# A change to a kernel

A Trainium2 kernel in raw Bass. Each change is traced through the code before it is run; then its result is given, and at the end why.

## The inputs

From the reference program:

~~~python
D_MODEL = 1024
BATCH = 1
SEQ = 256
DEPTH = 2
A_HEADS = 4
A_KEY_DIM = 128
A_VAL_DIM = 128
A_KEY_WIDTH = A_HEADS * A_KEY_DIM
A_WIDTH = A_HEADS * A_VAL_DIM
HGRN_CHUNK = 64
B_WIDTH = D_MODEL - A_WIDTH
B_BLOCKS = 8
B_BLOCK_DIM = B_WIDTH // B_BLOCKS
B_CONV = 4
RG_C = 8.0
C_HEADS = 16
C_HEAD_DIM = D_MODEL // C_HEADS
Q_BLOCK = 128
D_FF = 2816
FFN_CONV = 3
EPS = 1e-6
N_EVEN = (DEPTH + 1) // 2
N_ODD = DEPTH // 2
EVEN_SIZES = (A_KEY_WIDTH, A_KEY_WIDTH, A_WIDTH, A_WIDTH, B_WIDTH, B_WIDTH)
EVEN_IN = sum(EVEN_SIZES)
ODD_SIZES = (D_MODEL, D_MODEL, D_MODEL, C_HEADS)
ODD_IN = sum(ODD_SIZES)
N_MIXERS = 2
N_EVEN_2 = (DEPTH + 1) // 2
N_ODD_2 = DEPTH // 2
MLA_HEADS = 16
QK_NOPE = 64
QK_ROPE = 32
V_DIM = 64
Q_LORA = 384
KV_LORA = 256
MLA_IN = Q_LORA + KV_LORA + QK_ROPE
ROPE_THETA = 10000.0
NEG_INF = -1e30
S5_GROUP = 16
S5_GROUPS = D_MODEL // S5_GROUP
S5_STATE = 64
DT_MIN = 0.001
DT_MAX = 0.1
N_EXPERTS = 8
TOP_K = 2
D_FF_EXPERT = 3584
def setup_inputs(seed=0):
    out = dict(first_inputs(seed))
    for name, value in second_inputs(seed + 1).items():
        if name != "x":
            out[name + "_2"] = value
    return out
def setup_inputs(seed=0):
    import zlib
    import numpy as np
    out = dict(_drawn_inputs(seed))
    spreads = {}
    factors = {'hgrn_lb_logits': 4.924,
     'rg_ba': 8.0,
     'rg_bx': 8.0,
     'ffn_conv_b': 3.364,
     'mix_norm_2': 2.893,
     'mla_q_norm_2': 8.0,
     'mla_kv_norm_2': 5.224,
     's5_lambda_re_2': 64.0,
     's5_lambda_im_2': 26.824,
     's5_log_dt_2': 39.2,
     's5_b_re_2': 59.384,
     's5_b_im_2': 50.248,
     's5_c_re_2': 29.936,
     's5_c_im_2': 51.24,
     'ffn_norm_2': 3.825}
    for name, (base, spread) in spreads.items():
        noise = np.random.default_rng([zlib.crc32(name.encode()), seed]).standard_normal(out[name].shape)
        drawn = base * np.exp(spread * noise) if base else spread * noise
        out[name] = __import__('jax').numpy.asarray(drawn.astype(out[name].dtype))
    for name, factor in factors.items():
        out[name] = (out[name] * factor).astype(out[name].dtype)
    return out
~~~

## The kernel

This version passes the check below. Parts that the changes do not touch are left out, as marked.

~~~python
from contextlib import ExitStack
import numpy as np
import concourse.bass as bass
from concourse import mybir
P = 128
T = 256
D = 1024
KD = D // P
HEADS = 16
HD = D // HEADS
ROPE = 32
EPS = 1e-6
# ... lines 13 to 28 left out
UNIT_TILES = 6
WORK = 4
# ... lines 31 to 47 left out
LINEAR = {
    "even_in": (24, 8), "even_out": (8, 8), "odd_qk": (16, 8), "odd_out": (8, 8),
    "mla_in": (6, 8), "mla_uq": (12, 3), "mla_uk": (8, 2), "mla_o": (8, 8),
    "s5_in": (8, 8), "s5_glu": (16, 8),
}
LINEAR_ORDER = list(LINEAR)
def phase_units(name):
    if name in LINEAR:
        tiles, k = LINEAR[name]
        per = UNIT_TILES if k == KD else tiles
# ... lines 58 to 63 left out
STREAM = ["even_in", "even_out", "ffn0", "odd_qk", "odd_v", "odd_out", "ffn1", "mla_in", "mla_uq",
          "mla_uk", "mla_uv", "mla_o", "ffn2", "s5_in", "s5_glu"]
# ... lines 66 to 72 left out
TILE0, _t = {}, 0
for _name in LINEAR_ORDER:
    TILE0[_name] = _t
# ... lines 76 to 117 left out
class Order:
    def __init__(self, eng, sem):
        self.eng, self.sem, self.n = eng, sem, 0
    def mark(self, instruction):
        instruction.then_inc(self.sem, 1)
        self.n += 1
        return self.n
    def wait(self, n=None):
        self.eng.wait_ge(self.sem, self.n if n is None else n)
def build_program(nc, a):
    ctx = ExitStack()
    with ctx:
        def sb(name, shape, dt=F32):
            return ctx.enter_context(nc.sbuf_tensor(name, shape, dt))
        def sem(name):
            return ctx.enter_context(nc.semaphore(name))
        slots = [sb(f"slot{i}", [P, SLOT]) for i in range(SLOTS)]
        xT = sb("xT", [P, KD, T])
        hT = sb("hT", [P, KD, T])
        sq = sb("sq", [P, KD, T])
        yT = sb("yT", [P, KD, T])
        mixT = sb("mixT", [P, KD, T])
        proj = sb("proj", [P, 20, T])
        vtok = sb("vtok", [P, 2, D])
        scr = sb("scr", [P, 38 * T])
        xbp = sb("xbp", [P, RG_TILES, T + 3])
        rgw = sb("rgw", [P, 2, RG_TILES, P])
        vec = sb("vec", [P, N_VEC])
        cst = sb("cst", [P, N_CST])
        wf = sb("wf", [P, KD, HEADS])
        wr = sb("wr", [P, KD, EXPERTS])
        ones = sb("ones", [P, P])
        rms = sb("rms", [P, T])
        rstd = sb("rstd", [P, T])
        stat = sb("stat", [P, HEADS, 9])
        tiny = sb("tiny", [P, 24, 8])
        idx = sb("idx", [P, 2, 8], mybir.dt.uint32)
        col = sb("col", [P, 32])
        crowded = sb("crowded", [P, 1], mybir.dt.int32)
        pos_i = sb("pos_i", [1, T], mybir.dt.int32)
        ident = cst[:, CST["ident"]:CST["ident"] + P]
        mask = cst[:, CST["mask"]:CST["mask"] + P]
        rot = cst[:, CST["rot"]:CST["rot"] + P]
        chunk_mask = cst[:, CST["chunk"]:CST["chunk"] + T]
        time_row = cst[:, CST["time"]:CST["time"] + T]
        before = cst[:, CST["before"]:CST["before"] + P]
        pair_row = cst[:, CST["pair"]:CST["pair"] + PAIRS]
        iota8 = cst[:, CST["iota8"]:CST["iota8"] + 8]
        def v(name, i, n=1):
            return vec[:, VEC[name] + i:VEC[name] + i + n]
        def part(start, tiles=1):
            return scr[:, start * T:(start + tiles) * T]
        ps = ctx.enter_context(nc.psum_tensor("ps", [P, 8, 512], F32))
        def acc(i):
# ... lines 172 to 177 stand in the diff
            return ps[:, 4 + k, (j % 2) * T:(j % 2) * T + T]
        def sum_of(name):
            return ps[:, 4, 0:T] if name in ("n3", "n7") else acc(0)
        def turned_chunk(g, c):
            return ps[:, g, c % 4 * P:c % 4 * P + P]
        def out_chunk(g, c):
            return ps[:, c // 4 * 2 + g, c % 4 * P:c % 4 * P + P]
        def tokens(n):
            return tok[:, n // 2, n % 2 * 512:n % 2 * 512 + 512]
        def y_sum(d):
            return ps[:, d // 5, d % 5 * CAP:d % 5 * CAP + CAP]
        def pair(f, k):
            return ps[:, 4 + f % 2 * 2 + k, 0:T]
        small_loaded = sem("small_loaded")
        x_loaded = sem("x_loaded")
        s5_loaded = sem("s5_loaded")
        slot_loaded = [sem(f"slot_loaded{i}") for i in range(SLOTS)]
        slot_free = sem("slot_free")
        cleared = sem("cleared")
        x_turned = sem("x_turned")
        x_ready = sem("x_ready")
        h_ready = sem("h_ready")
        y_scaled = sem("y_scaled")
        up_scaled = sem("up_scaled")
        sq_ready = sem("sq_ready")
        sum_ready = sem("sum_ready")
        presummed = sem("presummed")
        rms_ready = sem("rms_ready")
        rstd_ready = sem("rstd_ready")
        tile_ready = sem("tile_ready")
        tile_taken = sem("tile_taken")
        up_ready = sem("up_ready")
        gate_init = sem("gate_init")
        gate_conv = sem("gate_conv")
        gate_act = sem("gate_act")
        val_init = sem("val_init")
        conv_step = sem("conv_step")
        hid_ready = sem("hid_ready")
        acc_ready = sem("acc_ready")
        mix_ready = sem("mix_ready")
        act_own, dve_own = sem("act_own"), sem("dve_own")
        hg = {n: sem("hg_" + n) for n in (
            "forget", "logf", "bcum", "decay", "exps", "gated", "vturned", "vtaken", "scores",
            "scopied", "masked", "kturned", "ktaken", "upd", "state", "out", "outtaken", "total",
            "root", "lbdiff", "lbexp")}
        rg = {n: sem("rg_" + n) for n in (
            "softplus", "rate", "conv", "product", "gates", "decay", "square", "root")}
        at = {n: sem("at_" + n) for n in (
            "flog", "fscaled", "rcol", "rcoltaken", "fbias", "logsig", "c", "vtile", "vtaken", "scores", "max", "exp", "prob",
            "pturned", "eventaken", "oddtaken", "out", "posrow", "poscol", "reduced", "trig", "turned", "roped")}
        s5 = {n: sem("s5_" + n) for n in (
            "dt", "angle", "mag", "trig", "bbar", "bturned", "btaken", "steps", "turns", "phase", "sincos",
            "astep", "cstep", "kcopied", "kernel", "aturned", "ataken", "bu", "rotated", "turned", "sums", "state", "y", "ysum", "z")}
        rt = {n: sem("rt_" + n) for n in (
# ... lines 232 to 301 left out
        def _(sp):
# ... lines 303 to 308 left out
            for name in STREAM:
                sizes, u0, w = phase_units(name), UNIT0[name], a["w_" + name]
                def load(u, unit, name=name, sizes=sizes, w=w, u0=u0):
                    sp.wait_ge(slot_free, unit + u0 + 1)
# ... lines 313 to 333 left out
            for h in range(RING):
                for s in ring_slots[0:1 if h < 3 else 2]:
                    sp.wait_ge(slot_free, SLOTS + max(n for n in range(len(LOADED))
# ... lines 337 to 357 left out
                sp.dma_start(a["out"][g], proj[:, 0:8].rearrange("p a n -> p (a n)")[
                    :, g * D:(g + 1) * D]).then_inc(out_stored, 16)
            sp.wait_ge(out_stored, 32)
        @block.gpsimd
        def _(pool):
            pool.memset(ones[:, :], 1.0).then_inc(cleared, 1)
            pool.memset(xbp[:, :, 0:3], 0.0).then_inc(cleared, 1)
            pool.wait_ge(hg["scopied"], 2)
            pool.affine_select(out=sc, in_=sc, pattern=[[0, 16], [1, CHUNK]], base=0,
                               channel_multiplier=-1, compare_op=ALU.is_ge, fill=0.0
                               ).then_inc(hg["masked"], 1)
            def phase(q):
                if q >= 2:
                    pool.wait_ge(s5["state"], q - 1)
                pool.wait_ge(s5["steps"], 4 * (q + 1))
                pool.tensor_scalar(ss[q % 2], sv, ROUND, -ROUND, ALU.add, ALU.add
                                   ).then_inc(s5["turns"], 1)
                pool.wait_ge(s5["turns"], q + 1)
                pool.tensor_tensor(sv, sv, ss[q % 2], ALU.subtract).then_inc(s5["phase"], 1)
            def difference(q):
                pool.wait_ge(s5["turned"], q + 1)
                pool.tensor_tensor(sC[q % 2], sC[q % 2], sD[q % 2], ALU.subtract
                                   ).then_inc(s5["sums"], 1)
            phase(0)
            for q in range(KD):
                difference(q)
                if q + 1 < KD:
                    phase(q + 1)
        @block.scalar
        def _(act):
            own = Order(act, act_own)
            def squares(name, src, ready, first, at_=0):
                for c in range(dict(NORMS)[name]):
                    act.wait_ge(ready, first + c + 1)
                    act.activation(sq[:, at_ + c], src[:, c], ACT.Square).then_inc(sq_ready, 1)
            def root(name):
                n = NORM_NO[name]
                act.wait_ge(sum_ready, n + 1)
                if n:
                    act.wait_ge(rstd_ready, n)
                act.activation(rms[:, :], sum_of(name), ACT.Sqrt, bias=EPS,
                               scale=1.0 / (P * dict(NORMS)[name])).then_inc(rms_ready, 1)
            def pre_norm(name):
                squares(name, xT, x_ready, (X_VERSION[name] - 1) * KD)
                root(name)
            def late_norm(name, gain, i0, table=None):
                for c in range(KD):
                    act.wait_ge(x_ready, (X_VERSION[name] - 1) * KD + c + 1)
                    act.activation(hT[:, c], xT[:, c], ACT.Copy, scale=v(gain, i0 + c)
                                   ).then_inc(h_ready, 1)
                    act.activation(sq[:, c], xT[:, c], ACT.Square).then_inc(sq_ready, 1)
                root(name)
                if table:
                    act.activation(stat[:, 0, 0:1], ones[:, 0:1], table)
            def take(phase, i, dst, func=ACT.Copy, **kw):
# ... lines 413 to 418 stand in the diff
                for i in range(KD + 1):
                    if i < KD:
                        take(phase, i, yT[:, i])
                    if i:
                        act.wait_ge(tile_taken, TILE0[phase] + i)
                        act.activation(sq[:, i - 1], yT[:, i - 1], ACT.Square).then_inc(sq_ready, 1)
                root(name)
            def post_ffn_norm(no, name):
                for i in range(KD):
                    act.wait_ge(acc_ready, no * KD + i // 2 * 2 + 2)
                    act.activation(sq[:, i], acc(i), ACT.Square).then_inc(sq_ready, 1)
                root(name)
            def hgrn_rglru():
                def gates(j):
                    for k, (dst, bias) in enumerate(((gr_, "rg_ba"), (gi_, "rg_bx"))):
                        act.wait_ge(rg["product"], j // 2 * 4 + 4)
                        act.activation(dst[:, j], gate(j, k), ACT.Sigmoid, bias=v(bias, j)
                                       ).then_inc(rg["gates"], 1)
                def outputs(b):
                    act.wait_ge(hg["out"], b + 1)
                    act.activation(oo[:, b * 512:(b + 1) * 512], ps[:, 2 + b, :], ACT.Copy
                                   ).then_inc(hg["outtaken"], 1)
                    act.activation(sq[:, 2 * b:2 * b + 2].rearrange("p a n -> p (a n)"),
                                   ps[:, 2 + b, :], ACT.Square).then_inc(hg["outtaken"], 1)
                for i in range(4):
                    take("even_in", i, proj[:, 4 + i], ACT.Sigmoid)
                take("even_in", 4, proj[:, 8])
                act.wait_ge(hg["forget"], 4)
                act.activation(lf, proj[:, 4:8].rearrange("p a n -> p (a n)"), ACT.Ln
                               ).then_inc(hg["logf"], 1)
                take("even_in", 5, proj[:, 9])
                take("even_in", 6, proj[:, 10])
                act.wait_ge(hg["bcum"], 4)
                act.activation(eb, bc, ACT.Exp).then_inc(hg["exps"], 1)
                act.activation(en, bc, ACT.Exp, scale=-1.0).then_inc(hg["exps"], 1)
                take("even_in", 7, proj[:, 11])
                act.wait_ge(hg["decay"], 1)
                act.activation(ed, ed, ACT.Exp).then_inc(hg["exps"], 1)
                for i in range(8, 12):
                    take("even_in", i, xbp[:, i - 8, 3:3 + T])
                gates(0)
                gates(1)
                take("even_in", 12, proj[:, 0], ACT.Silu)
                gates(2)
                gates(3)
                act.wait_ge(rg["rate"], 2)
                act.wait_ge(rg["gates"], 2 * RG_TILES)
                for j in range(RG_TILES):
                    act.activation(rm[:, j], gr_[:, j], ACT.Tanh, scale=tiny[:, SP4, j:j + 1]
                                   ).then_inc(rg["decay"], 1)
                take("even_in", 13, proj[:, 1], ACT.Silu)
                take("even_in", 14, proj[:, 2], ACT.Silu)
                for j in range(RG_TILES):
                    act.activation(ra[:, j], gr_[:, j], ACT.Exp, scale=tiny[:, SP8, j:j + 1]
# ... lines 473 to 590 left out
            def mla():
                late_norm("m0", "mix_norm", 0)
                squares("mq", mraw, tile_taken, TILE0["mla_in"])
                squares("mkv", mraw[:, 3:5], tile_taken, TILE0["mla_in"] + 3, at_=3)
# ... lines 595 to 616 left out
            def s5_mixer():
# ... lines 618 to 653 left out
                for q in range(KD):
                    n = TILE0["s5_in"] + q
                    act.wait_ge(tile_ready, n + 1)
                    act.activation(split(proj[:, q]), whole(ps[:, 2 + n % 2, 0:T]), ACT.Copy
                                   ).then_inc(tile_taken, 1)
                    sincos(q)
                for q in range(KD):
                    act.wait_ge(s5["ysum"], q + 1)
                    act.activation(whole(hT[:, q]), split(sq[:, q]), ACT.Gelu_apprx_tanh
                                   ).then_inc(s5["z"], 1)
                for j in range(KD):
                    take("s5_glu", 2 * j, mixT[:, j])
                    take("s5_glu", 2 * j + 1, sq[:, j], ACT.Sigmoid)
# ... lines 667 to 693 left out
            def experts():
                act.wait_ge(mo["flag"], 1)
                with act.If(act.value_load(crowded[0:1, 0:1], min_val=0, max_val=1) == 1):
# ... lines 697 to 700 left out
                    for b in range(4):
                        act.wait_ge(rt["hturned"], b + 1)
                        for c in (2 * b, 2 * b + 1):
                            act.activation(hT[:, c], ps[:, 4 + b, c % 2 * T:c % 2 * T + T], ACT.Copy,
# ... lines 705 to 772 left out
        def _(pe):
            def need(phase, u):
                n = UNIT0[phase] + u
                pe.wait_ge(slot_loaded[n % SLOTS], LOADED[n])
                return slots[n % SLOTS]
# ... lines 778 to 794 left out
            def busy(products, bank):
                for _ in range(products):
                    pe.matmul(ps[:, bank, 0:T], ones[:, :], chunk_mask, start=True, stop=True,
                              skip_group_check=True)
            def linear(phase, src, ready, first, some=None, ring=WORK, bank0=4):
                tiles, k = LINEAR[phase]
                per = UNIT_TILES if k == KD else tiles
                for i in some or range(tiles):
                    n = TILE0[phase] + i
                    if i % per == 0 or some:
                        w = need(phase, i // per)
                    if n >= ring:
                        pe.wait_ge(tile_taken, n - ring + 1)
                    for c in range(k):
                        if i == 0:
                            pe.wait_ge(ready, first + c + 1)
                        o = ((i % per) * k + c) * P
                        m = pe.matmul(ps[:, bank0 + n % ring, 0:T], w[:, o:o + P], src[:, c],
                                      start=c == 0, stop=c == k - 1, skip_group_check=True)
                    m.then_inc(tile_ready, 1)
                    if i % per == per - 1 or i == tiles - 1:
                        pe.wait_ge(tile_ready, n + 1)
                        pe.sem_inc(slot_free, 1)
            def feed_forward(phase):
                n_ft = FFN[phase]
                def up(f, i):
# ... lines 821 to 825 left out
                    for k in range(2):
                        for c in range(KD):
                            o = ((k * FT_UNIT + half) * KD + c) * P
                            m = pe.matmul(pair(f, k), w[:, o:o + P], hT[:, c], start=c == 0,
                                          stop=c == KD - 1, skip_group_check=True)
                        m.then_inc(up_ready, 1)
                def down(f, i, first=False, last=False):
# ... lines 833 to 841 left out
                    if half == FT_UNIT - 1 and not last:
                        m.then_inc(slot_free, 1)
                w = need(phase, 0)
                if phase == "ffn2":
                    pe.wait_ge(tile_taken, TILE0["mla_o"] + KD)
                for c in range(KD):
                    pe.wait_ge(h_ready, H0[LATE[phase]] + c + 1)
                    for k in range(2):
                        o = (k * FT_UNIT * KD + c) * P
                        m = pe.matmul(pair(0, k), w[:, o:o + P], hT[:, c], start=c == 0,
# ... lines 852 to 867 left out
                pe.sem_inc(slot_free, 1)
            def hgrn_rglru():
                tiles = LINEAR["even_in"][0]
                def project(i):
                    if i % UNIT_TILES == 0:
                        project.w = need("even_in", i // UNIT_TILES)
                    if i >= 2:
                        pe.wait_ge(tile_taken, i - 1)
                    for c in range(KD):
                        if i == 0:
                            pe.wait_ge(h_ready, H0["n0"] + c + 1)
                        o = (i % UNIT_TILES * KD + c) * P
                        m = pe.matmul(even_tile(i), project.w[:, o:o + P], hT[:, c], start=c == 0,
                                      stop=c == KD - 1, skip_group_check=True)
                    m.then_inc(tile_ready, 1)
                    if i % UNIT_TILES == UNIT_TILES - 1 or i == tiles - 1:
                        pe.wait_ge(tile_ready, i + 1)
                        pe.sem_inc(slot_free, 1)
                def turn_values():
                    pe.wait_ge(tile_taken, 8)
# ... lines 888 to 1017 left out
            def values(phase, src, k, n0):
                units = len(phase_units(phase))
                for half in range(2):
                    if half < units:
                        w = need(phase, half)
# ... lines 1023 to 1029 left out
                    if units == 2 or half == 1:
                        pe.wait_ge(at["vtile"], n0 + 2 * half + 2)
                        pe.sem_inc(slot_free, 1)
            def fox():
                linear("odd_qk", hT, h_ready, H0["n4"], range(1))
                for c in range(KD):
                    m = pe.matmul(acc(2)[0:HEADS], wf[:, c, :], hT[:, c], start=c == 0,
# ... lines 1037 to 1039 left out
                linear("odd_qk", hT, h_ready, H0["n4"], range(1, 3))
# ... lines 1041 to 1044 left out
                linear("odd_qk", hT, h_ready, H0["n4"], range(3, 16))
                pe.wait_ge(at["fscaled"], 1)
                pe.wait_ge(at["rcoltaken"], 1)
                values("odd_v", hT, KD, 0)
                pe.wait_ge(tile_taken, TILE0["odd_qk"] + 16)
# ... lines 1050 to 1057 left out
            def mla():
                linear("mla_in", hT, h_ready, H0["m0"], range(2))
                presummed_total("m0")
                linear("mla_in", hT, h_ready, H0["m0"], range(2, 6))
                busy(2, 3)
# ... lines 1063 to 1067 left out
                busy(6, 3)
                linear("mla_uq", mnorm, h_ready, H0["mq"])
                linear("mla_uk", mnorm[:, 3:5], h_ready, H0["mkv"])
                pe.wait_ge(tile_taken, TILE0["mla_uk"] + 8)
                for i in range(5):
                    if i >= WORK:
                        pe.wait_ge(at["roped"], i - WORK + 1)
                    pe.matmul(work(i), rot, qpe_raw[:, i] if i < 4 else mraw[:, 5], start=True,
                              stop=True, skip_group_check=True).then_inc(at["turned"], 1)
                values("mla_uv", mnorm[:, 3:5], 2, 4)
                pe.wait_ge(at["roped"], 5)
                def products(heads):
                    head_products(heads)
                    for qb in range(2):
                        for h in heads:
                            r = ROPE * (h % 4)
                            pe.matmul(ps[:, 4 + h % 4, qb * P:(2 * qb + 1) * P],
                                      proj[r:r + ROPE, 16 + h // 4, qb * P:(qb + 1) * P],
                                      kpe[r:r + ROPE, 0:(qb + 1) * P], start=False, stop=False,
                                      skip_group_check=True)
                attention("mla", products)
                linear("mla_o", mixT, mix_ready, mix0["mla_o"])
            def s5_mixer():
                total("m2")
                def projected(some):
                    linear("s5_in", hT, h_ready, H0["m2"], some, 2, 2)
                def inputs(q):
                    pe.wait_ge(tile_taken, TILE0["s5_in"] + q + 1)
                    if q:
                        pe.wait_ge(s5["rotated"], q)
                    for r in range(2):
                        for i, w in enumerate((aT, bT)):
                            for j in range(4):
                                k = 32 * j
                                m = pe.matmul(ps[:, 4 + j, r * PAIRS:(r + 1) * PAIRS],
                                              w[k:k + 32, r, q, :],
                                              proj[k:k + 32, q, i * PAIRS:(i + 1) * PAIRS],
                                              start=i == 0, stop=i == 1, skip_group_check=True)
                    m.then_inc(s5["bu"], 1)
                def outputs(q):
                    if q >= 2:
                        pe.wait_ge(s5["ysum"], q - 1)
                    terms = [(r, x[q % 2]) for r, x in ((0, sA), (0, sC), (1, sB), (1, sD))]
                    for j in range(4):
                        k = 32 * j
                        pe.matmul(ps[k:k + 32, q % 2, 0:PAIRS], k0T[k:k + 32, q, :],
                                  proj[k:k + 32, q, 0:PAIRS], start=True, stop=False,
                                  skip_group_check=True)
                    pe.wait_ge(s5["state"], q + 1)
                    for w, a, b, n in ((caT, 1, PAIRS, PAIRS - 1), (cT, PAIRS, T, PAIRS)):
                        for i, (r, x) in enumerate(terms):
                            for j in range(4):
                                k = 32 * j
                                m = pe.matmul(ps[k:k + 32, q % 2, a:b], w[:, r, q, k:k + 32],
# ... lines 1122 to 1127 stand in the diff
                    m = pe.transpose(ps[:, 4 + n // 4, (n % 4) * P:(n % 4 + 1) * P],
                                     bbar[:, r, 4 * q:4 * q + 4, :].rearrange("p t c -> p (t c)"),
                                     ident)
                    if n % 4 == 3:
                        m.then_inc(s5["bturned"], 1)
                pe.wait_ge(s5_loaded, 32)
                for r in range(2):
                    for q in range(KD):
                        for j in range(4):
                            k = 32 * j
                            m = pe.matmul(ps[k:k + 32, 1, r * T + q * 32:r * T + q * 32 + 32],
                                          bbar[:, r, 4 * q + j, :], cT[:, r, q, k:k + 32],
                                          start=r == q == 0, stop=True, skip_group_check=True)
                m.then_inc(s5["kernel"], 1)
                pe.wait_ge(s5["astep"], 2)
                for n in range(16):
                    r, q = divmod(n, 8)
                    if n % 4 == 0:
                        pe.wait_ge(s5["btaken"], n // 4 + 1)
                    m = pe.transpose(ps[:, 4 + n // 4, (n % 4) * P:(n % 4 + 1) * P],
                                     abar[:, r, 4 * q:4 * q + 4, :].rearrange("p t c -> p (t c)"),
                                     ident)
                    if n % 4 == 3:
                        m.then_inc(s5["aturned"], 1)
                projected((0,))
                pe.wait_ge(s5["ataken"], 4)
                pe.wait_ge(s5["cstep"], 2)
                inputs(0)
                pe.wait_ge(s5["kernel"], 2)
                for q in range(KD):
# ... lines 1158 to 1169 stand in the diff
                if c == 4:
                    pe.wait_ge(mo["htaken"], 2)
                for g in range(2):
                    m = pe.transpose(turned_chunk(g, c), xT[:, c, g * P:(g + 1) * P], ident)
                if c % 4 == 3:
                    m.then_inc(mo["hturned"], 1)
                for g in range(2):
                    m = pe.matmul(ps[:, 2, g * 8:g * 8 + 8], xT[:, c, g * P:(g + 1) * P], wr[:, c, :],
                                  start=c == g == 0, stop=c == KD - 1, skip_group_check=True)
                if c == KD - 1:
                    m.then_inc(rt["logits"], 1)
            def router():
                pe.wait_ge(tile_taken, TILE0["s5_glu"] + 2 * KD)
                for c in range(KD):
                    m = pe.matmul(ps[:, 6 + c // 4, c % 4 * P:c % 4 * P + P],
                                  v("final_norm", c).to_broadcast([P, P]), ident, start=True, stop=True,
                                  skip_group_check=True)
                    if c % 4 == 3:
                        m.then_inc(fin["row"], 1)
                pe.wait_ge(mo["sel"], 2)
                both = sel[:].rearrange("p g n -> p (g n)")
                pe.matmul(ps[:, 3, 0:16], before, both, start=True, stop=False,
                          skip_group_check=True)
                for k in (8, 16):
                    pe.matmul(ps[:, 3, k:k + 8], ones[:, :], sel[:, 0], start=False, stop=k == 8,
# ... lines 1195 to 1200 stand in the diff
            def down_weights(f, rounds):
                pe.wait_ge(moe_down_loaded[f % RING], rounds * 16 + 16 * (f // RING + 1))
                return downs[f % RING]
            def experts_dense():
                pe.wait_ge(rt["comb"], 2)
                for e in range(EXPERTS):
                    for g in range(2):
                        m = pe.matmul(acc(e)[:, g * P:(g + 1) * P],
                                      tiny[:, CB0 + g, e:e + 1].to_broadcast([P, P]), ident,
                                      start=True, stop=True, skip_group_check=True)
                    if e % 2:
                        m.then_inc(rt["spread"], 1)
                pe.wait_ge(rt["taken"], 4)
                pe.wait_ge(rt["diag"], 2)
                for c in range(KD):
                    for g in range(2):
                        m = pe.matmul(ps[:, 4 + c // 2, c % 2 * T + g * P:c % 2 * T + (g + 1) * P],
                                      vtok[:, g, c * P:(c + 1) * P], mixd[g], start=True, stop=True,
                                      skip_group_check=True)
                    if c % 2:
                        m.then_inc(rt["hturned"], 1)
                pe.wait_ge(rt["taken"], 4 + KD)
                for b in range(4):
                    pe.matmul(ps[:, b, 0:1], ident, mask[:, 0:1], start=True, stop=False,
                              skip_group_check=True)
                with pe.Fori(0, EXPERTS) as e:
                    def up(f):
                        w = up_weights(f, e * (FE_TILES // RING))
                        for k in range(2):
                            for c in range(KD):
                                o = (k * KD + c) * P
                                m = pe.matmul(pair(f, k), w[:, o:o + P], hT[:, c], start=c == 0,
                                              stop=c == KD - 1, skip_group_check=True)
                            m.then_inc(up_ready, 1)
                    def down(f):
                        w = down_weights(f, e * (FE_TILES // RING))
                        pe.wait_ge(hid_ready, e * FE_TILES + (FT0["moe"] + f + 1))
                        for d in range(KD):
                            m = pe.matmul(acc(d), w[:, d * P:(d + 1) * P], hid[f % 4],
                                          start=False, stop=False, skip_group_check=True)
                        m.then_inc(moe_free, 1)
                    up(0)
                    for f in range(FE_TILES):
                        if f + 1 < FE_TILES:
                            up(f + 1)
                        down(f)
                pe.wait_ge(moe_free, RING + EXPERTS * FE_TILES)
                pe.sem_inc(acc_ready, KD)
                pe.wait_ge(x_ready, X_VERSION["mf"] * KD)
                for c in range(KD):
                    for g in range(2):
                        m = pe.transpose(out_chunk(g, c), xT[:, c, g * P:(g + 1) * P], ident)
                    if c % 4 == 3:
                        m.then_inc(out_turned, 1)
            def experts_gathered():
                def gather(e, bank0):
                    pe.wait_ge(mo["pick"], 2 * e + 2)
                    for b in range(2):
                        for k in range(4):
                            c = 4 * b + k
                            for g in range(2):
                                for s in range(0, P, STRIP):
                                    m = pe.matmul(ps[s:s + STRIP, bank0 + b, k * CAP:(k + 1) * CAP],
                                                  vtok[:, g, c * P + s:c * P + s + STRIP],
                                                  pick[:, g], start=g == 0, stop=g == 1,
                                                  skip_group_check=True)
                        m.then_inc(mo["gathered"], 1)
                def turn_sums(e):
                    if e < EXPERTS - 1:
                        pe.wait_ge(mo["yetaken"], 2 * e + 2)
                    else:
                        pe.wait_ge(mo["yetaken"], 2 * e + 1)
                        pe.wait_ge(fin["ytaken"], 1)
                    for d in range(KD):
                        m = pe.transpose(ps[0:CAP, 2 + d // 4, d % 4 * P:d % 4 * P + P], ysum[:, d],
                                         ident)
                        if d % 4 == 3:
                            m.then_inc(mo["yturned"], 1)
                def turn_place(e):
                    pe.wait_ge(mo["weighted"], 2 * e + 2)
                    pe.wait_ge(mo["added"], e * 4 + 2)
                    for g in range(2):
                        m = pe.transpose(ps[0:CAP, 2, g * P:(g + 1) * P], weighted[:, g], ident)
                    m.then_inc(mo["pturned"], 1)
                def spread(e, n, bank):
                    pe.matmul(ps[:, bank, :], place[:, n // 2 * P:n // 2 * P + P],
                              ye[:, n % 2 * 512:n % 2 * 512 + 512], start=True, stop=True,
                              skip_group_check=True).then_inc(mo["spread"], 1)
                def up(e, f, i=0):
                    w = up_weights(f, i + e * (FE_TILES // RING))
                    for k in range(2):
                        for c in range(KD):
                            if f == k == 0:
                                pe.wait_ge(mo["xready"], e * KD + c + 1)
                            for s in range(0, P, STRIP):
                                o = (k * KD + c) * P + s
                                m = pe.matmul(pair(f, k)[s:s + STRIP, 0:CAP],
                                              w[:, o:o + STRIP], xg[e % 2][:, c], start=c == 0,
                                              stop=c == KD - 1, skip_group_check=True)
                        m.then_inc(up_ready, 1)
                def down(e, f, i=0):
                    w = down_weights(f, i + e * (FE_TILES // RING))
                    pe.wait_ge(hid_ready, i * RING + (e * FE_TILES + FT0["moe"] + f + 1))
                    if f == 0 and e:
                        pe.wait_ge(mo["yetaken"], 2 * e)
                    for d in range(KD):
                        for s in range(0, P, STRIP):
                            o = d * P + s
                            m = pe.matmul(y_sum(d)[s:s + STRIP], w[:, o:o + STRIP],
                                          hid[f % 4][:, 0:CAP], start=f == 0 and d % 5 == 0,
# ... lines 1311 to 1316 stand in the diff
                        up(e, f + 1)
                        if e and f == SPREAD_AT - 1:
                            turn_sums(e - 1)
                        if e and SPREAD_AT <= f < SPREAD_AT + 4:
                            n = f - SPREAD_AT
                            if n == 0:
                                pe.wait_ge(mo["yeready"], 2 * e)
                                pe.wait_ge(mo["place"], e)
                            pe.wait_ge(mo["added"], (e - 1) * 4 + n + 1)
                            spread(e - 1, n, 2 + n % 2)
                        if f == PLACE_AT:
                            turn_place(e)
                        if f == GATHER_AT and e + 1 < EXPERTS:
                            pe.wait_ge(mo["place"], e + 1)
                            gather(e + 1, 2)
                        down(e, f)
                    with pe.Fori(0, (FE_TILES - 1 - SINGLE) // RING) as i:
                        for f in range(SINGLE, SINGLE + RING):
                            up(e, f + 1, i)
                            down(e, f, i)
                    if e + 1 < EXPERTS:
                        up(e + 1, 0)
                    down(e, FE_TILES - 1)
                turn_sums(EXPERTS - 1)
                pe.wait_ge(mo["yeready"], 2 * EXPERTS - 1)
                pe.wait_ge(fin["yeready"], 1)
                for n in range(4):
                    spread(EXPERTS - 1, n, 4 + n)
            def experts():
                pe.sem_inc(moe_free, RING)
                pe.wait_ge(mo["flag"], 1)
                pe.wait_ge(mo["posm"], 2)
                pe.wait_ge(mo["htaken"], 4)
                pe.wait_ge(fin["rowtaken"], 2)
                with pe.If(pe.value_load(crowded[0:1, 0:1], min_val=0, max_val=1) == 0):
                    experts_gathered()
                with pe.Else():
                    experts_dense()
            pe.sem_inc(slot_free, SLOTS)
            pe.wait_ge(small_loaded, 16 * 6)
            pe.wait_ge(x_loaded, 16)
            pe.wait_ge(cleared, 2)
            xin = proj[:, 0:8].rearrange("p a n -> p (a n)")
            for c in range(KD):
                for g in range(2):
                    m = pe.transpose(acc(c)[:, g * P:(g + 1) * P],
                                     xin[:, g * D + c * P:g * D + (c + 1) * P], ident)
                m.then_inc(x_turned, 1)
            pe.wait_ge(x_ready, KD)
            total("n0")
            hgrn_rglru()
            linear("even_out", mixT, mix_ready, mix0["even_out"])
            busy(3, 3)
            presummed_total("n1")
            busy(9, 3)
            feed_forward("ffn0")
            busy(3, 7)
            presummed_total("n3")
            busy(8, 7)
            fox()
            linear("odd_out", mixT, mix_ready, mix0["odd_out"])
            busy(3, 3)
            presummed_total("n5")
            busy(9, 3)
            feed_forward("ffn1")
            busy(3, 7)
            presummed_total("n7")
            busy(8, 7)
# ... lines 1385 to 1390 left out
        def _(dve):
# ... lines 1392 to 1399 left out
            def gain_tile(name, c, gain, i0, dst=hT):
# ... lines 1401 to 1433 left out
            def hgrn_rglru():
                def convolve(j):
                    dve.wait_ge(tile_taken, 8 + j + 1)
# ... lines 1437 to 1445 left out
                for h in range(A_HEADS):
                    dve.wait_ge(tile_taken, h + 1)
# ... lines 1448 to 1492 left out
                dve.wait_ge(tile_taken, 16)
# ... lines 1494 to 1516 left out
                for j in range(RG_TILES):
                    dve.wait_ge(tile_taken, 20 + j + 1)
# ... lines 1519 to 1552 left out
            def fox():
                def take_tile(i):
                    n = TILE0["odd_qk"] + i
                    dve.wait_ge(tile_ready, n + 1)
                    dve.scalar_tensor_tensor(out=proj[:, i], in0=work(n),
                                             scalar=HD ** -0.5 if i < KD else 1.0, in1=rstd[:, :],
                                             op0=ALU.mult, op1=ALU.mult).then_inc(tile_taken, 1)
# ... lines 1560 to 1708 left out
            def mla():
                add_squares("m0")
                reciprocal("m0")
                for i in range(6):
                    n = TILE0["mla_in"] + i
                    dve.wait_ge(tile_ready, n + 1)
                    dve.tensor_tensor(mraw[:, i], work(n), rstd[:, :], ALU.mult
                                      ).then_inc(tile_taken, 1)
                dve.wait_ge(tile_taken, TILE0["mla_in"] + 6)
# ... lines 1718 to 1735 left out
                for c in range(KD):
                    dve.wait_ge(tile_taken, TILE0["mla_o"] + c + 1)
# ... lines 1738 to 1748 left out
            def s5_mixer():
                pre_norm("m2", xT, hT, "mix_norm", 8)
# ... lines 1751 to 1756 left out
                for q in range(KD):
# ... lines 1758 to 1766 left out
                    dve.tensor_tensor(A, ur, cos_, ALU.mult).then_inc(s5["rotated"], 1)
                    own.wait()
                    dve.wait_ge(s5["rotated"], q + 1)
# ... lines 1770 to 1795 left out
                for c in range(KD):
                    dve.wait_ge(tile_taken, TILE0["s5_glu"] + 2 * c + 2)
# ... lines 1798 to 1932 left out
            def experts():
                dve.sem_inc(mo["added"], 2)
# ... lines 1935 to 1974 left out
            pre_norm("n0", xT, hT, "norm_gains", 0)
# ... lines 1976 to 2011 left out
def layouts(i):
# ... lines 2013 to 2039 left out
    f["w_s5_in"] = linear_units(i["s5_w_in_2"][0], phase_units("s5_in"))
    w = i["s5_w_glu_2"][0].reshape(D, 2, KD, P).transpose(0, 2, 1, 3).reshape(D, 2 * D)
    f["w_s5_glu"] = linear_units(w, phase_units("s5_glu"))
# ... lines 2043 to 2106 left out
~~~

## The check

Each version is built for the chip and then run in the instruction-level simulator with its race detector on. The run must end, and the outputs must be finite and agree with the reference within bounds. A version can fail by a data race, a semaphore race, a deadlock, NaN or inf, wrong values, a read of memory that it has not written, or a refusal by the build. The simulator fills memory that was never written with NaN and refuses most reads of bytes that still belong to an earlier tile.

## Change 1, to the kernel above

~~~diff
--- before.py
+++ after.py
@@ -172,6 +172,8 @@
             return ps[:, i // 2, (i % 2) * T:(i % 2) * T + T]
         def work(i):
             return ps[:, 4 + i % WORK, 0:T]
+        def glu_tile(i):
+            return ps[:, 2 + i if i < 2 else 4 + (i - 2) % WORK, 0:T]
         def even_tile(i):
             return ps[:, 6 + i % 2, 0:T]
         def gate(j, k):
@@ -413,6 +415,7 @@
                 n = TILE0[phase] + i
                 act.wait_ge(tile_ready, n + 1)
                 src = (ps[:, 2 + n % 2, 0:T] if phase == "s5_in" else
+                       glu_tile(i) if phase == "s5_glu" else
                        even_tile(i) if phase == "even_in" else work(n))
                 act.activation(dst, src, func, **kw).then_inc(tile_taken, 1)
             def post_linear_norm(phase, name):
@@ -1122,6 +1125,24 @@
                                               x[:, j, 0:n], start=False, stop=i == 3,
                                               skip_group_check=True)
                     m.then_inc(s5["y"], 1)
+                def glu(i, chunks):
+                    n = TILE0["s5_glu"] + i
+                    w = need("s5_glu", i // UNIT_TILES)
+                    if chunks[0] == 0:
+                        pe.wait_ge(tile_taken, n - 3 if i >= 6 else TILE0["s5_in"] + KD)
+                        if i == 2:
+                            pe.wait_ge(s5["rotated"], KD)
+                    for c in chunks:
+                        if i < 3:
+                            pe.wait_ge(s5["z"], c + 1)
+                        o = (i % UNIT_TILES * KD + c) * P
+                        m = pe.matmul(glu_tile(i), w[:, o:o + P], hT[:, c], start=c == 0,
+                                      stop=c == KD - 1, skip_group_check=True)
+                    if chunks[-1] == KD - 1:
+                        m.then_inc(tile_ready, 1)
+                        if i % UNIT_TILES == UNIT_TILES - 1 or i == 2 * KD - 1:
+                            pe.wait_ge(tile_ready, n + 1)
+                            pe.sem_inc(slot_free, 1)
                 pe.wait_ge(s5["bbar"], 2)
                 for n in range(16):
                     r, q = divmod(n, 8)
@@ -1158,12 +1179,19 @@
                     if q + 1 < KD:
                         projected((q + 1,))
                         inputs(q + 1)
+                    if q == KD - 1:
+                        glu(0, range(KD - 1))
+                        glu(1, range(KD - 1))
                     outputs(q)
-                for j in range(KD):
-                    for i in (2 * j, 2 * j + 1):
-                        linear("s5_glu", hT, s5["z"], 0, (i,))
-                    if j:
-                        turn_tokens(j - 1)
+                glu(2, range(KD - 1))
+                for i in range(3):
+                    glu(i, (KD - 1,))
+                for i in range(3, 2 * KD):
+                    glu(i, range(KD))
+                    if i % 2:
+                        if i == 3:
+                            pe.wait_ge(tile_taken, TILE0["s5_glu"] + 1)
+                        turn_tokens(i // 2 - 1)
                 turn_tokens(KD - 1)
             def turn_tokens(c):
                 pe.wait_ge(x_ready, (X_VERSION["m3"] - 1) * KD + c + 1)
@@ -1195,6 +1223,7 @@
                               skip_group_check=True)
                 pe.matmul(ps[:, 3, 16:24], ones[:, :], sel[:, 1], start=False, stop=True,
                           skip_group_check=True).then_inc(mo["pos"], 1)
+                busy(4, 1)
             def up_weights(f, rounds):
                 pe.wait_ge(moe_up_loaded[f % RING], rounds * 16 + 16 * (f // RING + 1))
                 return ups[f % RING]
@@ -1311,6 +1340,7 @@
                                           stop=f == FE_TILES - 1, skip_group_check=True)
                     m.then_inc(moe_free, 1)
                 gather(0, 2)
+                busy(2, 0)
                 up(0, 0)
                 for e in range(EXPERTS):
                     for f in range(SINGLE):
~~~

### Trace

1. Hunks in order.
 - `glu_tile(i)`: i=0 is bank 2, i=1 bank 3, i=2..5 banks 4..7, i=6 bank 4 again.
 - `take`: ACT reads `glu_tile(i)` for "s5_glu" and still increments `tile_taken`.
 - New `glu(i, chunks)`: a projection that can stop before its last chunk; touches `slots`, `hT`, `tile_taken`, `s5["rotated"]`, `s5["z"]`, `tile_ready`, `slot_free`.
 - Main loop: tiles 0 and 1, chunks 0..6, now precede `outputs(7)`; tile 2 follows; chunk 7 of the three comes next; then tiles 3..15 whole, with `turn_tokens` after odd tiles.
 - `router`: `busy(4, 1)` writes bank 1, columns 0:256, after the `pos` matmul.
 - `experts_gathered`: `busy(2, 0)` writes bank 0 after `gather(0, 2)`.

2. Constants. The tiles before s5_in sum to 24+8+16+8+6+12+8+8 = 90, so `TILE0["s5_in"]` = 90 and `TILE0["s5_glu"]` = 98. The wait for tiles 0..5 is `tile_taken` >= 90+8 = 98: all s5_in tiles have been read by ACT. s5_in used banks 2 and 3 (`ps[:, 2 + n % 2, 0:T]`), so the opening writes of glu tiles 0 and 1 come after the last read of either bank.

3. Can the early tiles deadlock? `glu(0, range(KD - 1))` waits `s5["z"]` up to 7. ACT's z for c=6 waits `ysum` 7, which belongs to `outputs(6)`; PE issued that in trip q=6, before this point. ACT reaches the z loop after taking s5_in tiles 0..7 and `sincos(7)`. PE issued tile 7 by `projected((7,))` in trip 6, and Pool's `phase(7)` needs `state` 6 and `steps` 32, neither from `outputs(7)`. Chunk 7 needs z=8, hence `outputs(7)`, and `glu(i, (KD - 1,))` is issued after it. `outputs(7)` waits `ysum` 6, already implied by z=7. The DVE lines between `rotated` and `ysum` are left out, but nothing printed makes ysum 7 depend on output 8. No cycle appears.

4. Does the Gelu overwrite `hT` while s5_in still reads it? ACT's first z follows its take of s5_in tile 7, gated by `tile_ready` 98. That increment is on the last s5_in matmul, and the TensorE page of the Trainium skill says that matmuls complete in program order. Every projection read has ended.

5. Open accumulation groups. Tiles 0 and 1 stay open across `outputs(7)`, which writes bank 7 % 2 = 1. Tile 2 is open in bank 4 while chunk 7 goes to banks 2, 3 and 4. The PSUM page of the Trainium skill says that a first matmul clears bits over its own bank and the quadrants written. The open glu tiles share no bank with each other or with `outputs(7)`, and chunk 7 has `start=False` with `stop=True`. The sums complete properly.

6. Banks 4..7 held the `inputs(7)` result. For i=2 PE waits `s5["rotated"]` 8, the same handshake by which `inputs(q)` reuses those banks (`rotated` >= q). Which read is marked last sits in partly omitted DVE lines; however chunk 0 of tile 2 follows the z waits for tiles 0 and 1, and `outputs(7)` with `state` 8, and the state is formed from the rotated input. Tiles 3..5 are later on the same queue.

7. Reuse of banks. i=6: n=104, wait 101, so tiles 98, 99 and 100 are taken, and tile 100 (i=2) was in bank 4. i=7: wait 102, tile 101 was in bank 5. i=15: n=113, wait 110, tile 109 (i=11) was in bank 5; (15-2)%4 = 1, bank 5. The distance of four holds throughout.

8. `tile_ready` order: increments come only with chunk 7, in the order i=0,1,2 and then 3..15, so 99, 100, 101, ... match ACT's `n + 1`. `slot_free`: i=5, 11 and 15 release, each after `tile_ready` n+1, three releases for three units as the removed `linear` gave. Tiles 0..2 call `need` twice for unit 0, whose slot is not released until i=5.

9. `hT` readiness: tiles i>=3 have no z wait. Tile 0's last chunk waits z=8 earlier on the same PE queue, so all chunks exist.

10. `turn_tokens` writes banks 0, 1 and 2. The new user of bank 2 is glu tile 0. At i=3 PE waits `tile_taken` 99, meaning tile 98 was read. Banks 0 and 1 held `outputs(6)` and `outputs(7)`; z=8 implies ysum 8, so they were read. The call indices are i=3 to 0, i=5 to 1, i=15 to 6, then 7: the removed nest's order. `turn_tokens(4)` at i=11 waits `htaken` 2 with tiles 0..11 issued, as under the old j=5. Logits clear bank 2 with `start=c == g == 0`, after tile 0 is gone. Bank 3's next writer is the `pos` matmul, after `tile_taken` 114.

11. `busy(4, 1)`: bank 1 holds `turned_chunk(1, 4..7)`, released by `mo["hturned"]` 2. Its readers report `mo["htaken"]`, and 4 is awaited only in `experts()`, after `router` ends. Does anything earlier order those reads? `router` has waited `tile_taken` 114, `fin["row"]` work is PE's own, and `mo["sel"]` 2. Whether the selection follows the copies out of banks 0 and 1 depends on which engine copies and on whether the token scale comes from those same reads; those lines are left out. If sel is computed on DVE from bank 2 alone while ACT still copies, the four busy matmuls would collide with a reader of bank 1. If the copies precede sel on its producer, or feed it, the wait on `sel` covers them. The `htaken` 4 wait in `experts()` also guards `vtok` for the gather, so its presence does not settle the matter. This stays open.

12. `busy` itself: `ones` and `chunk_mask` are constants written and loaded before PE's first transposes (`cleared` 2, `small_loaded` 96), and the output is 256 fp32 columns in one bank. Nobody reads the result.

13. `busy(2, 0)`: bank 0 had `turned_chunk(0, ...)`, and `experts()` waited `htaken` 4 first. The next use is `y_sum(0..4)`, whose first matmul has `start=f == 0 and d%5 == 0`, clearing the bits; the rest of that bank's columns are then overwritten. Gather is in banks 2 and 3, apart from bank 0. In the dense arm this line is not executed.

14. Weighing. The glu rearrangement closes on counts, banks and semaphores. The riskiest new access is `busy(4, 1)` on bank 1; the line that would close it is `pe.wait_ge(mo["sel"], 2)`, provided that selection follows the token copies. No printed line establishes a conflict. A pass is the likelier forecast, with a PSUM race on bank 1 as the chief alternative.

Verdict before the run: it passes the check (chance of passing: 66 in 100).

### Result

The version failed with a data race.

~~~text
PsumBankConflict: PSUM bank conflict (core 0): PE WRITE(ps) and the earlier Activation READ(ps) both use PSUM bank 1, partitions 0-31, and nothing orders them: the earlier instruction is Activation instruction #622 and engine PE is only synchronized with Activation instructions through #615.
Prior Instruction I-1726 : ACT Activation out=[dt.float32@vtok_set+1536:[[2048, 128], [1, 512]]] in=[dt.float32@ps_set+512:[[4096, 128], [1, 512]], 0, 1, 0] func=ActivationFunctionType.Copy  update:S[mo_htaken]++1
Current Instruction I-5594 :  PE Matmult out=[dt.float32@ps_set+512:[[4096, 128], [1, 256]]] in=[dt.float32@cst_set+384:[[1160, 128], [1, 256]], dt.float32@ones_set:[[128, 128], [1, 128]]] start_tensor_calc=True stop_tensor_calc=True tile_size=(128, 128) tile_position=(0, 0) 
~~~

## Trying a fix

Step 11 found it: `busy(4, 1)` is the PE write to bank 1. Activation #622, a copy into `vtok` that increments `mo["htaken"]`, may still be reading that bank; PE is synchronized only through #615. The repair needs `htaken` 4 before `busy(4, 1)`; `busy(2, 0)` already follows it.

~~~diff
--- before.py
+++ after.py
@@ -1224,4 +1224,5 @@
                 pe.matmul(ps[:, 3, 16:24], ones[:, :], sel[:, 1], start=False, stop=True,
                           skip_group_check=True).then_inc(mo["pos"], 1)
+                pe.wait_ge(mo["htaken"], 4)
                 busy(4, 1)
             def up_weights(f, rounds):
~~~

The count 4 covers all four token copies, so every read of banks 0 and 1 ends before the busy matmuls. The transposes and the `pos` matmul are issued earlier, and `experts()` already waits for the same count, so a deadlock is unlikely. What remains is a left-out Activation line that needs later PE work before a copy, or a second conflict past this point that the first one hid. Chance of passing: 88 in 100.

The patched version passed the check.

The run confirms that `htaken` 4 before `busy(4, 1)` orders the bank 1 reads, and that no deadlock or second fault appears; the patched version was not run on a chip. The lines of the token copies are left out: the message shows one of them incrementing `mo["htaken"]`, and that count 4 covers them all is inferred from the wait in `experts()` and borne out by the run. The patch cures the fault. It gives up any overlap of these filler matmuls with the token copies. Moving `busy(4, 1)` behind the same wait in `experts()` would give the same order, but no run tested that.

## Why change 1 failed

The rule is in the message and on the PSUM page of the Trainium skill: a TensorE write and a ScalarE read on one bank and quadrant must be ordered. Before the change nothing wrote bank 1 between the transposes and `pe.wait_ge(mo["htaken"], 4)` in `experts()`, so that later wait protected the copies.

The page says that overlapping accesses raise `PSUM_COLLISION` and mostly give the reader wrong data. On a chip. `vtok` could therefore receive wrong data, depending on timing (not run).

The trace in hindsight. Step 11 went to the right place, named bank 1, the chunks, `mo["htaken"]` and the late wait, and then left the question open. Step 14 turned that open question into a pass with "No printed line establishes a conflict". That reversed the burden: a write needs an order that is shown, and none was.

Step 11 allowed that `pe.wait_ge(mo["sel"], 2)` might cover the token copies. The printed code gave a warning against resting on it. `turn_tokens` marks the logits with their own `rt["logits"]`, separate from `mo["hturned"]`, so the selection can have an input of its own beside the copies (its lines are left out). `router` waits on `tile_taken`, which counts glu reads, and not on `htaken`. The explicit wait for `htaken` 4 in `experts()` protects the copies only from writers of bank 1 that come after it.

Step 13 had the contrast at hand: `busy(2, 0)` comes after that wait. The patched version gives `busy(4, 1)` the same order.

To carry over. When filler matmuls are added to a PSUM bank, find the reads and writes by other engines of the same bank and quadrants. For those that come before, require a wait earlier on the PE queue that implies their completion, directly or through other ordered waits; a wait that stands after the new write does not count. Those that come after must in turn be ordered after the matmuls.
